# A change to a kernel

A Trainium2 kernel in Tile. Each change is traced through the code before it is run; then its result is given, and at the end why.

## The inputs

From the reference program:

~~~python
D_MODEL = 1024
BATCH = 1
SEQ = 256
DEPTH = 1
CONV_DIM = 512
CONV_GROUPS = 8
CONV_K = 3
HGRN_HEADS = 4
HGRN_DK = 128
HGRN_DV = 128
HGRN_FDIM = HGRN_HEADS * HGRN_DK
HGRN_VDIM = HGRN_HEADS * HGRN_DV
CHUNK = 32
N_BRANCH = 2
IN_COL_SIZES = (CONV_DIM, CONV_DIM, CONV_DIM,
                HGRN_FDIM, HGRN_FDIM, HGRN_FDIM, HGRN_VDIM, HGRN_VDIM,
                D_MODEL, D_MODEL)
IN_COLS = 3 * CONV_DIM + 3 * HGRN_FDIM + 2 * HGRN_VDIM + N_BRANCH * D_MODEL
N_EXPERTS = 32
TOP_K = 4
D_FF = D_MODEL
SWIGLU_ALPHA = 1.702
SWIGLU_LIMIT = 7.0
MOE_BLOCK = 256
DN_ALPHA = (2.0 * DEPTH) ** 0.25
DN_BETA = (8.0 * DEPTH) ** -0.25
LN_EPS = 1e-5
RMS_EPS = 1e-6
kernel_name = "hybrid_conv_hgrn2_moe_deepnorm_encoder"
_drawn_inputs = setup_inputs
def setup_inputs(seed: int = 0) -> dict:
    key = jax.random.key(seed)
    ks = jax.random.split(key, 20)
    f32 = jnp.float32
    def nrm(k, shape, s):
        return jax.random.normal(k, shape, f32) * s
    return {
        "x": nrm(ks[0], (BATCH, SEQ, D_MODEL), 1.0),
        "w_in": nrm(ks[1], (DEPTH, D_MODEL, IN_COLS), D_MODEL ** -0.5),
        "conv_w": nrm(ks[2], (DEPTH, CONV_K, CONV_DIM), CONV_K ** -0.5),
        "p_a": nrm(ks[3], (DEPTH, CONV_DIM, D_MODEL), CONV_DIM ** -0.5),
        "hgrn_lb_logits": nrm(ks[4], (2, DEPTH + 1, HGRN_FDIM), 0.3),
        "hgrn_norm_w": 1.0 + nrm(ks[5], (DEPTH, HGRN_VDIM), 0.02),
        "p_b": nrm(ks[6], (DEPTH, HGRN_VDIM, D_MODEL), HGRN_VDIM ** -0.5),
        "w_o": nrm(ks[7], (DEPTH, D_MODEL, D_MODEL), D_MODEL ** -0.5 * DN_BETA),
        "ln1_g": 1.0 + nrm(ks[8], (DEPTH, D_MODEL), 0.02),
        "ln1_b": nrm(ks[9], (DEPTH, D_MODEL), 0.02),
        "w_router": nrm(ks[10], (DEPTH, D_MODEL, N_EXPERTS), D_MODEL ** -0.5),
        "b_router": nrm(ks[11], (DEPTH, N_EXPERTS), 0.01),
        "w1": nrm(ks[12], (DEPTH, N_EXPERTS, D_MODEL, 2 * D_FF), D_MODEL ** -0.5),
        "b1": nrm(ks[13], (DEPTH, N_EXPERTS, 2 * D_FF), 0.01),
        "w2": nrm(ks[14], (DEPTH, N_EXPERTS, D_FF, D_MODEL), D_FF ** -0.5 * DN_BETA),
        "b2": nrm(ks[15], (DEPTH, N_EXPERTS, D_MODEL), 0.01),
        "ln2_g": 1.0 + nrm(ks[16], (DEPTH, D_MODEL), 0.02),
        "ln2_b": nrm(ks[17], (DEPTH, D_MODEL), 0.02),
    }
def setup_inputs(seed=0):
    import zlib
    import numpy as np
    out = dict(_drawn_inputs(seed))
    spreads = {}
    factors = {'hgrn_lb_logits': 5.659,
     'hgrn_norm_w': 8.0,
     'b_router': 3.28,
     'b1': 8.0,
     'b2': 8.0,
     'ln2_g': 2.857,
     'ln2_b': 2.874}
    for name, (base, spread) in spreads.items():
        noise = np.random.default_rng([zlib.crc32(name.encode()), seed]).standard_normal(out[name].shape)
        drawn = base * np.exp(spread * noise) if base else spread * noise
        out[name] = __import__('jax').numpy.asarray(drawn.astype(out[name].dtype))
    for name, factor in factors.items():
        out[name] = (out[name] * factor).astype(out[name].dtype)
    return out
~~~

## The kernel

This version passes the check below. Parts that the changes do not touch are left out, as marked.

~~~python
from contextlib import ExitStack
import concourse.bass as bass
import concourse.tile as tile
from concourse import mybir
from concourse._compat import with_exitstack
from concourse.bass import ds
from concourse.masks import make_identity
F32 = mybir.dt.float32
BF16 = mybir.dt.bfloat16
I32 = mybir.dt.int32
U32 = mybir.dt.uint32
F32R = mybir.dt.float32r
AF = mybir.ActivationFunctionType
OP = mybir.AluOpType
AX = mybir.AxisListType
P = 128
T = 256
NT = T // P
DM = 1024
NK = DM // P
CONV = 512
NH = 4
CH = 32
NCH = T // CH
NE = 32
TOPK = 4
DFF = 1024
CAP = 64
OFF = 1024.0
AHEAD = 400
NA, NB, NC_, ND = 4, 8, 4, 3
DN_ALPHA = 2.0 ** 0.25
LIMIT = 7.0
SW_ALPHA = 1.702
LN_EPS = 1e-5
RMS_EPS = 1e-6
@with_exitstack
def encoder(ctx: ExitStack, tc: tile.TileContext, x, w_in, conv_w, p_a, lbl, norm_w, p_b, w_o, ln1_g, ln1_b,
# ... lines 39 to 42 left out
    w_r, w1, b1, w2, b2 = w_r[0], w1[0], b1[0], w2[0], b2[0]
    out = out[0]
    mm = nc.tensor.matmul
    H2 = 2 * P
    const = ctx.enter_context(tc.tile_pool(name="const", bufs=1))
    psum = ctx.enter_context(tc.tile_pool(name="psum", bufs=4, space=bass.MemoryType.PSUM))
    chunks_a = ctx.enter_context(tc.tile_pool(name="chunks_a", bufs=NA, side="right"))
    mix_ctx = ExitStack()
    m1 = mix_ctx.enter_context(tc.tile_pool(name="operands", bufs=1))
    sp = mix_ctx.enter_context(tc.tile_pool(name="split", bufs=3))
    m2_ctx = ExitStack()
    mp = m2_ctx.enter_context(tc.tile_pool(name="mixer", bufs=1))
    hg_ctx = ExitStack()
    hp = hg_ctx.enter_context(tc.tile_pool(name="hgrn", bufs=1, side="right"))
    def bank(tag, name):
        return psum.tile([P, 512], F32, name=name, tag=tag)
    def rows_chunk(src, k, pool=chunks_a, cuts=1):
        ck = pool.tile([P, 2048], F32, name="ck")
        if k == 1:
            nc.sync.dma_start(ck, src)
            return ck
        v, src = ck.rearrange("p (k f) -> p k f", k=k), src.rearrange("(k p) f -> p k f", p=P)
        for i in range(cuts):
            ks = slice(i * k // cuts, (i + 1) * k // cuts)
            nc.sync.dma_start(v[:, ks], src[:, ks])
        return v
    xs = const.tile([P, NT, DM], F32, name="xs")
    nc.sync.dma_start(xs[:, 0, :], x[0:P, :])
    nc.sync.dma_start(xs[:, 1, :], x[P:T, :])
    xh = m1.tile([P, NK, T], F32R, name="xh", tag="xh")
    xl = m1.tile([P, NK, T], F32R, name="xl", tag="xl")
    yah = m1.tile([P, 4, T], F32R, name="yah", tag="yah")
    yal = m1.tile([P, 4, T], F32R, name="yal", tag="yal")
    ybh = m1.tile([P, 4, T], F32R, name="ybh", tag="ybh")
    ybl = m1.tile([P, 4, T], F32R, name="ybl", tag="ybl")
    NR = 64
    rows = mp.tile([NR, P], F32, name="rows")
# ... lines 80 to 86 left out
    ident = const.tile([P, P], F32, name="ident")
    make_identity(nc, ident)
    mhalf = const.tile([P, 2], F32, name="mhalf")
# ... lines 90 to 100 left out
    seg = mp.tile([P, 2 * T], F32, name="seg")
    nc.vector.memset(seg, 1.0)
    nc.vector.memset(seg.rearrange("p (c t) -> p c t", t=CH)[:, :, 0:1], 0.0)
    smask_f = mp.tile([P, 2, NT, CH], F32, name="smask_f")
# ... lines 105 to 111 left out
    smask = mp.tile([P, 2, NT, CH], U32, name="smask")
    nc.vector.tensor_copy(smask, smask_f)
    tri = const.tile([P, P], BF16, name="tri")
# ... lines 115 to 119 left out
    ones_sq = const.tile([P, P], BF16, name="ones_sq")
    nc.vector.memset(ones_sq, 1.0)
    iota_e = const.tile([P, NE], F32, name="iota_e")
    nc.gpsimd.iota(iota_e, pattern=[[1, NE]], base=0, channel_multiplier=0, allow_small_or_imprecise_dtypes=True)
    iota_s = const.tile([P, CAP], F32, name="iota_s")
    nc.gpsimd.iota(iota_s, pattern=[[1, CAP]], base=-int(OFF), channel_multiplier=0,
                   allow_small_or_imprecise_dtypes=True)
    ones_row = const.tile([1, P], F32, name="ones_row")
    nc.vector.memset(ones_row, 1.0)
    stack = const.tile([P, NE], F32, name="stack")
# ... lines 130 to 132 left out
    sel = const.tile([96, NE], BF16, name="sel")
# ... lines 134 to 136 left out
    cols = const.tile([P, NR], F32, name="cols")
# ... lines 138 to 142 left out
    lmax = mp.tile([P, 2, NH], F32, name="lmax")
    nc.vector.tensor_max(lmax, lg4[:, :, 0], lg4[:, :, 1])
    lex = mp.tile([P, 2, 2, NH], F32, name="lex")
# ... lines 146 to 148 left out
    lsum = mp.tile([P, 2, NH], F32, name="lsum")
    nc.vector.tensor_add(lsum, lex[:, :, 0], lex[:, :, 1])
    nc.vector.reciprocal(lsum, lsum)
    lb = mp.tile([P, 2, NH], F32, name="lb")
    nc.vector.tensor_mul(lb, lex[:, :, 0], lsum)
    oml = mp.tile([P, 2, NH], F32, name="oml")
    nc.vector.tensor_scalar(oml, lb, -1.0, 1.0, op0=OP.mult, op1=OP.add)
    def mm3(dst, st, mv, start, stop):
        for i, (a, b) in enumerate(((0, 0), (0, 1), (1, 0))):
            mm(dst, st[a], mv[b], start=start and i == 0, stop=stop and i == 2, skip_group_check=True)
    def two_parts(hi, lo, src, eng):
        nc.scalar.copy(hi, src)
        eng.tensor_tensor(lo, src, hi, op=OP.subtract)
    qT = mp.tile([P, NH, T], F32, name="qT", tag="qT")
    gwT = mp.tile([P, NH, T], F32, name="gwT")
    sg = mp.tile([P, 4, 2, 2, T], F32, name="sg")
    vm = hp.tile([P, NT, 2, 4, P], F32, name="vm")
    nc.gpsimd.memset(vm, 0.0)
    dgs = []
    for i in range(2):
        dg = hp.tile([P, NT, P], F32, name=f"dg{i}")
        nc.gpsimd.memset(dg, 0.0)
        dgs.append(dg)
    mxh = mxl = None
    op_, held = [], []
    steps = []
    later = []
    def add_step(src, shape, products, after=None, tiles=None):
        steps.append((src, shape, products, after, tiles))
    parts = {}
    def split(n):
        src, shape, _, _, tiles = steps[n]
        src = src()
        if tiles:
            hi, lo = tiles()
        else:
            hi = sp.tile([P] + shape, F32R, name="hi")
            lo = sp.tile([P] + shape, F32R, name="lo")
        nc.scalar.copy(hi, src)
        (nc.gpsimd if n % 4 == 3 else nc.vector).tensor_tensor(lo, src, hi, op=OP.subtract)
        parts[n] = (hi, lo)
    tasks = []
    def run(first, last):
        for n in range(first, last):
            if n + 2 < len(steps):
                split(n + 2)
            todo, later[:] = later[:], []
            for f in todo:
                f()
            _, _, products, after, _ = steps[n]
            w = parts.pop(n)
            for i in range(2):
                products(w, i)
                if i and after:
                    later.append(after)
                for t in list(tasks):
                    if n + i / 2 >= t[0] and next(t[1], "end") == "end":
                        tasks.remove(t)
    def project(c0, after, natural=False):
        state = {}
        def half(h):
            def src():
                if h == 0:
                    state["ck"] = rows_chunk(w_in[:, c0:c0 + H2], NK, cuts=2 if c0 == 1536 else 1)
                return state["ck"][:, h * 4:h * 4 + 4, :]
            def products(w, i):
                if h == 0 and i == 0:
                    state["ps"] = bank("a", "pj").rearrange("p (i f) -> p i f", i=2)
                pv = state["ps"]
                s = slice(i * P, (i + 1) * P)
                for k4 in range(4):
                    k = h * 4 + k4
                    st, sp_ = h == 0 and i == 0 and k4 == 0, k == NK - 1
                    if natural:
                        mm3(pv[:, i, :], (xh[:, k, s], xl[:, k, s]), (w[0][:, k4, :], w[1][:, k4, :]), st, sp_)
                    else:
                        mm3(pv[:, i, :], (w[0][:, k4, s], w[1][:, k4, s]), (xh[:, k, :], xl[:, k, :]), st, sp_)
            return src, products
        for h in range(2):
            src, products = half(h)
            add_step(src, [4, H2], products, (lambda: after(state["ps"])) if h else None)
    sig, vs, fac = {}, {}, {}
    def got_q(p):
        def f(ps):
            hs = slice(2 * p, 2 * p + 2)
            nc.scalar.activation(qT[:, hs, :], ps, AF.Sigmoid)
            later.append(lambda: nc.vector.tensor_mul(qT[:, hs, :], qT[:, hs, :], ps))
        return f
    def got_f(p, d):
        def f(ps):
            if d == 0:
                sig[p] = hp.tile([P, 2, 2, T], F32, name="s", tag="s", bufs=3)
            nc.scalar.activation(sig[p][:, d], ps, AF.Sigmoid)
        return f
    def got_i(p):
        def f(ps):
            vs[p] = hp.tile([P, NT, 2, P], F32, name="v", bufs=2)
            nc.vector.tensor_copy(vs[p], ps.rearrange("p n (h e) -> p n h e", h=2))
        return f
    def factors(p):
        s = sig[p]
        for d in range(2):
            for h2 in range(2):
                h = 2 * p + h2
                nc.vector.tensor_scalar(s[:, d, h2], s[:, d, h2], oml[:, d, h:h + 1], lb[:, d, h:h + 1], op0=OP.mult,
                                        op1=OP.add)
        yield
        lf = hp.tile([P, 2, 2, T], F32, name="lf")
        nc.scalar.activation(lf, s, AF.Ln)
        kk = hp.tile([P, 2, 2, T], F32, name="kk")
        nc.gpsimd.tensor_scalar(kk, s, -1.0, 1.0, op0=OP.mult, op1=OP.add)
        yield
        b = hp.tile([P, 2, 2 * T], F32, name="b")
        lff = lf.rearrange("p d h t -> p d (h t)")
        nc.vector.tensor_tensor_scan(b[:, 0, :], seg, lff[:, 0, :], 0.0, op0=OP.mult, op1=OP.add)
        nc.vector.tensor_tensor_scan(b[:, 1, ::-1], seg, lff[:, 1, ::-1], 0.0, op0=OP.mult, op1=OP.add)
        yield
        p0, nchk = b.ap[0], 2 * NCH
        b4 = b.rearrange("p d (c t) -> p d c t", t=CH)
        bref = bass.AP(tensor=b.tensor, offset=b.offset + CH // 2 - 1, ap=[p0, [2 * T + 1, 2], [CH, nchk], [0, CH]])
        blast = bass.AP(tensor=b.tensor, offset=b.offset + CH - 1, ap=[p0, [2 * T - CH + 1, 2], [CH, nchk], [0, CH]])
        qt = hp.tile([P, 2, 2, T], F32, name="qt")
        kt = hp.tile([P, 2, 2, T], F32, name="kt")
        kd = hp.tile([P, 2, 2, T], F32, name="kd")
        flat = lambda z: z.rearrange("p d h t -> p (d h t)")
        four = lambda z: z.rearrange("p d h (c t) -> p d (h c) t", t=CH)
        xx = hp.tile([P, 2, 2, T], F32, name="xx", tag="s", bufs=3)
        nc.vector.tensor_tensor(four(xx), b4, bref, op=OP.subtract)
        nc.gpsimd.tensor_tensor(four(kd), blast, b4, op=OP.subtract)
        yield
        qb = qT[:, None, 2 * p:2 * p + 2, :].to_broadcast([P, 2, 2, T])
        nc.scalar.activation(flat(qt), flat(xx), AF.Exp)
        yield
        nc.scalar.activation(flat(kt), flat(xx), AF.Exp, scale=-1.0)
        nc.vector.tensor_mul(qt, qt, qb)
        yield
        nc.scalar.activation(flat(kd), flat(kd), AF.Exp)
        nc.vector.tensor_mul(kt, kt, kk)
        yield
        eb, qp = lf, xx
        nc.scalar.activation(flat(eb), b.rearrange("p d t -> p (d t)"), AF.Exp)
        nc.gpsimd.tensor_tensor(kd, kd, kk, op=OP.mult)
        yield
        nc.gpsimd.tensor_tensor(qp, eb, qb, op=OP.mult)
        for c4 in range(4):
            r = slice(c4 * CH, (c4 + 1) * CH)
            nc.vector.tensor_copy(vm[r, :, :, c4, :], vs[p][r])
        fac[p] = (qt, kt, kd, qp, eb)
        yield
    def head(h):
# ... lines 299 to 312 left out
        cf = hp.tile([P, 2, NT, CH], F32, name="cf", bufs=2)
        nc.gpsimd.memset(cf, 0.0)
        yield
        kn = hp.tile([P, 2, NT, P], F32, name="kn", bufs=2)
        nc.scalar.copy(kn, kv4)
        nc.vector.copy_predicated(cf, smask, sc)
        for c4 in range(4):
            r = slice(c4 * CH, (c4 + 1) * CH)
            nc.vector.tensor_add(dg[r, :, r], cf[r, 0], cf[r, 1])
        yield
        S = hp.tile([P, 2, NCH, P], F32, name="S")
        for i in range(2):
            kvp = []
            for d in range(2):
                tt = i if d == 0 else 1 - i
                kvp.append(bank("b", "kvp").rearrange("p (c e) -> p c e", c=4))
                mm(kvp[d], kn[:, d, tt, :], vm[:, tt, h2, :, :], start=True, stop=True)
            yield
            for n in range(4 * i, min(4 * i + 4, NCH - 1)):
                for d in range(2):
                    step = 1 if d == 0 else -1
                    c = (0 if d == 0 else NCH - 1) + step * n
                    if n == 0:
                        nc.vector.tensor_copy(S[:, d, c + step, :], kvp[d][:, c % 4, :])
                    else:
                        last = c * CH + (CH - 1 if d == 0 else 0)
                        nc.vector.scalar_tensor_tensor(S[:, d, c + step, :], S[:, d, c, :],
                                                       eb[:, d, h2, last:last + 1], kvp[d][:, c % 4, :], op0=OP.mult,
# ... lines 341 to 343 left out
        for tt in range(NT):
            mm(o[:, tt, :], dg[:, tt, :], v[:, tt, h2, :], start=True, stop=False, skip_group_check=True)
            todo = [(d, tt * 4 + c4) for d in range(2) for c4 in range(4)
                    if (d, tt * 4 + c4) not in ((0, 0), (1, NCH - 1))]
            for d, c in todo:
                c4 = c % 4
# ... lines 350 to 352 left out
        yb = hp.tile([P, NT, P], F32, name="yb", bufs=2)
        ss = hp.tile([P, NT], F32, name="ss", bufs=2)
# ... lines 355 to 358 left out
        rs = hp.tile([P, NT], F32, name="rs", bufs=2)
        nc.gpsimd.tensor_tensor(rs, ss, mhalf[:, 0:NT], op=OP.pow)
        yield
        for tt in range(NT):
            nc.vector.tensor_scalar(yb[:, tt, :], o[:, tt, :], rs[:, tt:tt + 1], None, op0=OP.mult)
        yield
        tp = bank("b", "ytp")
# ... lines 366 to 373 left out
    def got_c(p):
        def f(ps):
            cz[p] = (mp.tile([P, 2, T], F32, name="cc"), mp.tile([P, 2, T + 2], F32, name="z"))
            nc.scalar.copy(cz[p][0], ps)
            nc.gpsimd.memset(cz[p][1][:, :, 0:1], 0.0)
            nc.gpsimd.memset(cz[p][1][:, :, T + 1:T + 2], 0.0)
        return f
    def got_h(p):
        def f(ps):
            cc, z = cz[p]
            nc.vector.tensor_mul(z[:, :, 1:T + 1], cc, ps)
            def conv():
                for i in range(2):
                    j = 2 * p + i
                    nc.vector.tensor_scalar(cc[:, i], z[:, i, 0:T], taps[:, 0, j:j + 1], None, op0=OP.mult)
                    for n in (1, 2):
                        nc.vector.scalar_tensor_tensor(cc[:, i], z[:, i, n:n + T], taps[:, n, j:j + 1], cc[:, i],
                                                       op0=OP.mult, op1=OP.add)
            later.append(conv)
        return f
    def got_b(p):
        def f(ps):
            cc, z = cz[p]
            nc.vector.tensor_mul(cc, cc, ps)
            later.append(lambda: two_parts(yah[:, 2 * p:2 * p + 2, :], yal[:, 2 * p:2 * p + 2, :], cc, nc.gpsimd))
        return f
    def got_g(p):
        def f(ps):
            hs = slice(2 * p, 2 * p + 2)
            nc.scalar.activation(gwT[:, hs, :], ps, AF.Sigmoid)
            def silu():
                for i in range(2):
                    h = 2 * p + i
                    nc.vector.scalar_tensor_tensor(gwT[:, h, :], gwT[:, h, :], nw[:, h:h + 1], ps[:, i, :],
                                                   op0=OP.mult, op1=OP.mult)
            later.append(silu)
        return f
    def got_gate(q, i):
        return lambda ps: nc.scalar.activation(sg[:, q, i], ps, AF.Sigmoid)
    wr = const.tile([P, NK, NE], F32, name="wr")
    br_col = mp.tile([NE, 1], F32, name="br_col")
    bsp = const.tile([96, 3 * DM], BF16, name="bsp")
    rrow = const.tile([P, 2, NE], F32, name="rrow")
    def load_small():
        nc.sync.dma_start(wr, w_r.rearrange("(k p) e -> p k e", p=P))
        nc.sync.dma_start(br_col, b_r.rearrange("a e -> e a"))
        yield
    def biases():
        for i, src in enumerate((b1[:, 0:DM], b1[:, DM:2 * DM], b2)):
            bf = mp.tile([96, DM], F32, name="bf", tag="qT")
            dst = bsp[:, i * DM:(i + 1) * DM]
            for r in range(3):
                nc.sync.dma_start(bf[r * NE:(r + 1) * NE, :], src)
            yield
            yield
            nc.scalar.copy(dst, bf)
            yield
            for r in range(1, 3):
                for q in range(r, 3):
                    s = slice(q * NE, (q + 1) * NE)
                    nc.gpsimd.tensor_tensor(bf[s], bf[s], dst[s], op=OP.subtract)
                    yield
                    nc.scalar.copy(dst[s], bf[s])
            yield
    def router_constants():
        gb = cols[:, 32:48].rearrange("p (i k) -> p k i", i=2)
        pe_ = bank("b", "pe_")
        for k in range(NK):
            g = slice(k % 4 * NE, (k % 4 + 1) * NE)
            mm(pe_[g, 0:2], wr[:, k, :], gb[:, k, :], start=k < 4, stop=k >= 4)
        yield
        nc.vector.tensor_tensor(wr, wr, g1c[:, :, None].to_broadcast([P, NK, NE]), op=OP.mult)
        rcol = mp.tile([P, 2], F32, name="rcol")
        nc.vector.tensor_copy(rcol, pe_[:, 0:2])
        nc.vector.tensor_add(rcol[0:NE, 1:2], rcol[0:NE, 1:2], br_col)
        yield
        pr_ = bank("b", "pr_")
        for i in range(2):
            mm(pr_[:, i * NE:(i + 1) * NE], rcol[:, 1 - i:2 - i].to_broadcast([P, P]), stack, start=True, stop=True)
        yield
        nc.vector.tensor_copy(rrow, pr_[:, 0:2 * NE].rearrange("p (i e) -> p i e", i=2))
        yield
    def branch(q, i):
        w, yh, yl = ((p_a, yah, yal), (p_b, ybh, ybl))[i]
        state = {}
        def src():
            if q % 2 == 0:
                branch_ck[i] = rows_chunk(w[:, q // 2 * 512:(q // 2 + 1) * 512], 4)
            return branch_ck[i][:, :, (q % 2) * H2:(q % 2 + 1) * H2]
        def products(wp, jj):
            if jj == 0:
                state["ps"] = bank("a", "ab").rearrange("p (i t) -> p i t", i=2)
            s = slice(jj * P, (jj + 1) * P)
            for k in range(4):
                mm3(state["ps"][:, jj, :], (wp[0][:, k, s], wp[1][:, k, s]), (yh[:, k, :], yl[:, k, :]),
                    jj == 0 and k == 0, k == 3)
        def after():
            nc.vector.tensor_mul(sg[:, q, i], sg[:, q, i], state["ps"])
            if i:
                def mix():
                    nc.vector.tensor_tensor(sg[:, q, 0], sg[:, q, 0], sg[:, q, 1], op=OP.add)
                    two_parts(mxh[:, 2 * q:2 * q + 2, :], mxl[:, 2 * q:2 * q + 2, :], sg[:, q, 0], nc.vector)
                mix()
        add_step(src, [4, H2], products, after)
    branch_ck = {}
    def out_step(k):
        def src():
            if k % 2 == 0:
                branch_ck["o"] = rows_chunk(w_o[k * P:(k + 2) * P, :], 2)
            return branch_ck["o"][:, k % 2, :]
        def products(w, tt):
            if k >= 4:
                if tt:
                    held.append((k, w))
                return
            if k == 0 and tt == 0:
                op_.extend([bank("b", f"op{n}{i}") for i in range(2)] for n in range(NT))
            for i in range(2):
                c, s = slice(i * 512, (i + 1) * 512), slice(tt * P, (tt + 1) * P)
                mm3(op_[tt][i], (mxh[:, k, s], mxl[:, k, s]), (w[0][:, c], w[1][:, c]), k == 0, False)
        tiles = None
        if k >= 6:
            tags = ("yah", "yal") if k == 6 else ("ybh", "ybl")
            tiles = lambda: [m1.tile([P, 1024], F32R, name=f"wo{k}{i}", tag=t) for i, t in enumerate(tags)]
        add_step(src, [1024], products, None, tiles)
    for p in range(2):
        project(1536 + p * H2, got_q(p))
        for d in range(2):
            project(2048 + d * 512 + p * H2, got_f(p, d))
        project(3072 + p * H2, got_i(p), natural=True)
        project(512 + p * H2, got_c(p))
        project(1024 + p * H2, got_h(p))
        project(p * H2, got_b(p))
        project(3584 + p * H2, got_g(p))
    for q in range(4):
        for i in range(2):
            project(4096 + i * DM + q * H2, got_gate(q, i))
    n_in = len(steps)
    for q in range(4):
        for i in range(2):
            branch(q, i)
    n_br = len(steps)
    for k in range(NK):
        out_step(k)
    tasks += [[3, load_small()], [7, factors(0)], [12, head(0)], [13, head(1)], [23, factors(1)], [28, head(2)],
              [29, head(3)], [34, biases()], [44, router_constants()]]
    ENG = {mybir.EngineType.PE, mybir.EngineType.Activation, mybir.EngineType.DVE, mybir.EngineType.Pool}
    with tc.manual_schedule(engines=ENG):
        split(0)
        split(1)
        run(0, 36)
    hg_ctx.close()
    rt = ctx.enter_context(tc.tile_pool(name="routing", bufs=1, side="right", reuse_waits="tile"))
    chunks_b = ctx.enter_context(tc.tile_pool(name="chunks_b", bufs=NB, side="right", reuse_waits="tile"))
    with tc.manual_schedule(engines=ENG):
        run(36, n_in)
        mxh = m1.tile([P, NK, T], F32R, name="mxh", tag="xh")
        mxl = m1.tile([P, NK, T], F32R, name="mxl", tag="xl")
        run(n_in, n_br + 4)
        assert not tasks
    m2_ctx.close()
    chunks_c = ctx.enter_context(tc.tile_pool(name="chunks_c", bufs=NC_, side="right", reuse_waits="tile"))
    run(n_br + 4, n_br + NK)
    def wo_part(tt, i, part):
        c, s = slice(i * 512, (i + 1) * 512), slice(tt * P, (tt + 1) * P)
        for k, w in part:
            mm3(op_[tt][i], (mxh[:, k, s], mxl[:, k, s]), (w[0][:, c], w[1][:, c]), False, k == NK - 1)
    def moe_tile(n):
        shape, dt, bufs = {"g": ([P, 512], F32, 1), "s": ([P, 512], F32, 2), "a": ([P, 512], F32, 1),
                           "aT": ([P, 4, P], F32, 2), "ys": ([P, 2, 512], F32, 1), "gT": ([P, 2, NT, P], F32, 2),
                           "br": ([1, 512], F32, 1), "gated": ([P, NT, 3, CAP], F32, 1), "xg": ([P, NK, 2 * CAP], F32, 2),
                           "oneh": ([P, NT, 2, CAP], F32, 2)}[n]
        return (rt if n in ("xg", "oneh") else ep).tile(shape, dt, name=n, tag=n, bufs=bufs)
    def norm_factors(stats, tag):
        mv = rt.tile([P, 2], F32, name=f"mv{tag}")
        nc.vector.bn_aggr(mv, stats)
        ve = rt.tile([P, 1], F32, name=f"ve{tag}")
        nc.vector.tensor_scalar(ve, mv[:, 1:2], LN_EPS, None, op0=OP.add)
        rs = rt.tile([P, 1], F32, name=f"rs{tag}")
        nc.gpsimd.tensor_tensor(rs, ve, mhalf[:, 0:1], op=OP.pow)
        return mv[:, 0:1], rs
    zn = xs
    msk = rt.tile([P, NT, NE], BF16, name="msk")
    mx = rt.tile([P, NT, 8], F32, name="mx")
    oh = rt.tile([P, NT * TOPK, NE], F32, name="oh")
    pos = const.tile([P, NT, NE], F32, name="pos")
    oneh0 = moe_tile("oneh")
    g0 = [None, None]
    def gather0(tt, ks=range(NK)):
        for k in ks:
            if tt == 0 and k % 4 == 0:
                g0[k // 4] = bank("b", f"g0{k}")
            mm(g0[k // 4][:, k % 4 * P:(k % 4 + 1) * P], zn[:, tt, k * P:(k + 1) * P],
               oneh0[:, tt].rearrange("p e s -> p (e s)"), start=tt == 0 and k % 4 == 0, stop=tt == 1,
               skip_group_check=True)
    def route(tt):
        hT = rt.tile([P, NK, P], F32, name="hT", tag="xg", bufs=2)
        st = rt.tile([P, 2, 6], F32, name=f"st1{tt}")
# ... lines 572 to 586 left out
        nm = rt.tile([P, 2], F32, name=f"nm{tt}")
        nc.vector.tensor_scalar(nm[:, 0:1], mu, -1.0, None, op0=OP.mult)
        yield
        rp = bank("a", "rp")
# ... lines 591 to 593 left out
        r4 = rt.tile([P, P], F32, name="r4")
# ... lines 595 to 599 left out
        lg = rt.tile([P, NE], F32, name="lg")
# ... lines 601 to 605 left out
        ix = rt.tile([P, 8], U32, name="ix")
        nc.vector.max(mx[:, tt, :], lg)
        nc.vector.max_index(ix, mx[:, tt, :], lg)
        ixf = rt.tile([P, TOPK], F32, name="ixf")
        nc.vector.tensor_copy(ixf, ix[:, 0:TOPK])
        oht = oh[:, tt * TOPK:(tt + 1) * TOPK, :]
        nc.vector.tensor_tensor(oht, iota_e[:, None, :].to_broadcast([P, TOPK, NE]),
                                ixf[:, :, None].to_broadcast([P, TOPK, NE]), op=OP.is_equal)
        with nc.allow_low_precision("zeros and ones"):
            nc.vector.tensor_reduce(msk[:, tt, :], oht.rearrange("p k e -> p e k"), axis=AX.X, op=OP.add)
        yield
# ... lines 617 to 620 left out
        nc.vector.tensor_copy(pos[:, tt, :], pp)
        nc.vector.tensor_tensor(oneh0[:, tt], iota_s[:, None, :].to_broadcast([P, 2, CAP]),
                                pos[:, tt, 0:2, None].to_broadcast([P, 2, CAP]), op=OP.is_equal)
        yield
    with tc.manual_schedule(engines={mybir.EngineType.PE, mybir.EngineType.DVE}):
        r0, r1 = route(0), route(1)
        wo_part(0, 0, held)
        wo_part(0, 1, held[:2])
        next(r0)
        next(r0)
        wo_part(0, 1, held[2:])
        wo_part(1, 0, held[:2])
        next(r0)
        wo_part(1, 0, held[2:3])
        next(r0)
        wo_part(1, 0, held[3:])
        next(r0)
        wo_part(1, 1, held[:3])
        next(r1)
        next(r0)
        wo_part(1, 1, held[3:])
        next(r1)
        gather0(0, range(4))
        next(r1)
        gather0(0, range(4, NK))
        for _ in range(3):
            next(r1)
        gather0(1)
    def gathered(gp, xg, kk):
        for k4 in range(4):
            k = 4 * kk + k4
            src = gp[:, k4 * P:(k4 + 1) * P]
            if kk:
                nc.scalar.activation(xg[:, k, :], src, AF.Identity, bias=b1c[:, k:k + 1], scale=g1c[:, k:k + 1])
            else:
                nc.vector.tensor_scalar(xg[:, k, :], src, g1c[:, k:k + 1], b1c[:, k:k + 1], op0=OP.mult, op1=OP.add)
    mix_ctx.close()
    ep = ctx.enter_context(tc.tile_pool(name="experts", bufs=1, reuse_waits="tile"))
    chunks_d = ctx.enter_context(tc.tile_pool(name="chunks_d", bufs=ND, side="right", reuse_waits="tile"))
    acc = ep.tile([P, NT, DM], F32, name="acc")
    xg0 = moe_tile("xg")
    for kk in range(2):
        gathered(g0[kk], xg0, kk)
    nxt = (oneh0, xg0)
    e4 = rt.tile([P, NT, TOPK], F32, name="e4")
    nc.vector.tensor_tensor(e4, mx[:, :, 0:TOPK], mx[:, :, 0:1].to_broadcast([P, NT, TOPK]), op=OP.subtract)
    nc.scalar.activation(e4, e4, AF.Exp)
    s4 = rt.tile([P, NT], F32, name="s4")
    nc.vector.tensor_reduce(s4, e4, axis=AX.X, op=OP.add)
    nc.vector.reciprocal(s4, s4)
    nc.vector.tensor_tensor(e4, e4, s4[:, :, None].to_broadcast([P, NT, TOPK]), op=OP.mult)
    nc.vector.tensor_tensor(oh, oh, e4.rearrange("p n k -> p (n k)")[:, :, None].to_broadcast([P, NT * TOPK, NE]),
                            op=OP.mult)
    gt = const.tile([P, NT, NE], F32, name="gt")
    nc.vector.tensor_reduce(gt, oh.rearrange("p (n k) e -> p n e k", n=NT), axis=AX.X, op=OP.add)
    gov = const.tile([P, NT, NE], F32, name="gov")
# ... lines 677 to 679 left out
        mm(cnt[0:1, 0:NE], ones_sq[:, 0:1], msk[:, tt, :], start=tt == 0, stop=tt == NT - 1)
    over = rt.tile([1, 2], F32, name="over")
    nc.vector.tensor_reduce(over[:, 0:1], cnt[0:1, 0:NE], axis=AX.X, op=OP.max)
    nc.vector.tensor_scalar(over[:, 1:2], over[:, 0:1], float(CAP), None, op0=OP.is_gt)
    over_i = const.tile([1, 1], I32, name="over_i")
    nc.vector.tensor_copy(over_i, over[:, 1:2])
    ring = [chunks_b] * NB + [chunks_c] * NC_ + [chunks_a] * NA + [chunks_d] * ND
    turn = [0]
    def slot():
        turn[0] += 1
        return ring[(turn[0] - 1) % len(ring)]
    def load_w1(e, pools=None):
        return [rows_chunk(w1[e, k * P:(k + 1) * P, :], 1, pools.pop(0) if pools else slot()) for k in range(NK)]
    def load_w2(e):
        return [rows_chunk(w2[e, 2 * q * P:(2 * q + 2) * P, :], 2, slot()) for q in range(4)]
    def row_b(cols_, half):
        ps = bank("b", "row_b")
        for k4 in range(4):
            k = half * 4 + k4
            mm(ps[:, k4 * P:(k4 + 1) * P], cols_[:, k:k + 1].to_broadcast([P, P]), ident, start=True, stop=True)
        return ps
    def gather(g):
        es = slice(2 * g, 2 * g + 2)
        oneh = moe_tile("oneh")
        nc.vector.tensor_tensor(oneh, iota_s[:, None, None, :].to_broadcast([P, NT, 2, CAP]),
                                pos[:, :, es, None].to_broadcast([P, NT, 2, CAP]), op=OP.is_equal)
        xg = moe_tile("xg")
        for kk in range(2):
            gp = bank("b", "gthp")
            for k4 in range(4):
                k = 4 * kk + k4
                for tt in range(NT):
                    mm(gp[:, k4 * P:(k4 + 1) * P], zn[:, tt, k * P:(k + 1) * P],
                       oneh[:, tt].rearrange("p e s -> p (e s)"), start=tt == 0, stop=tt == NT - 1)
            gathered(gp, xg, kk)
        return oneh, xg
    def scatter_weights(g, oneh):
        es = slice(2 * g, 2 * g + 2)
        gated = moe_tile("gated")
        nc.vector.tensor_tensor(gated[:, :, 0:2], oneh, gt[:, :, es, None].to_broadcast([P, NT, 2, CAP]), op=OP.mult)
        nc.vector.tensor_copy(gated[:, :, 2], gated[:, :, 0])
        tp = bank("b", "gtp").rearrange("p (o n t) -> p o n t", o=2, n=NT)
        for tt in range(NT):
            for o in range(2):
                nc.tensor.transpose(tp[:, o, tt, :], gated[:, tt, o:o + 2].rearrange("p e s -> p (e s)"), ident)
        gT = moe_tile("gT")
        nc.scalar.copy(gT, tp)
        return gT
    def swiglu(gl, ln):
        g, s, a = moe_tile("g"), moe_tile("s"), moe_tile("a")
        nc.vector.tensor_scalar(g, gl, LIMIT, None, op0=OP.min)
        nc.scalar.activation(s, g, AF.Sigmoid, scale=SW_ALPHA)
        nc.vector.tensor_scalar(a, ln, LIMIT, -LIMIT, op0=OP.min, op1=OP.max)
        nc.gpsimd.tensor_tensor(g, g, s, op=OP.mult)
        nc.vector.scalar_tensor_tensor(a, a, 1.0, g, op0=OP.add, op1=OP.mult)
        return a
    def bias_mm(dst, e, lo, n=512):
        mm(dst, sel[:, e:e + 1].to_broadcast([96, CAP]), bsp[:, lo:lo + n], start=True, stop=False)
    def first_layer(e, xg, c1):
        e2 = e % 2
        hb = [bank("a", f"hb{i}") for i in range(2)]
        for i in range(2):
            for ct in range(2):
                bias_mm(hb[i][ct * 64:(ct + 1) * 64, :], e, i * DFF + ct * 512)
        for k in range(NK):
            for i in range(2):
                for ct in range(2):
                    lo = i * DFF + ct * 512
                    mm(hb[i][ct * 64:(ct + 1) * 64, :], xg[:, k, e2 * CAP:(e2 + 1) * CAP], c1[k][:, lo:lo + 512],
                       start=False, stop=k == NK - 1)
        a = swiglu(hb[0], hb[1])
        tp = bank("a", "atp")
        for j in range(4):
            nc.tensor.transpose(tp[:, j * P:(j + 1) * P], a[:, j * P:(j + 1) * P], ident)
        aT = moe_tile("aT")
        nc.scalar.copy(aT, tp.rearrange("p (j s) -> p j s", j=4))
        return aT
    def second_bias(e, y):
        for half in range(2):
            ct = half ^ (e % 2)
            bias_mm(y[half][ct * 64:(ct + 1) * 64, :], e, 2 * DFF + half * 512)
    def second_layer(e, y, aT, c2):
        second_bias(e, y)
        for kt in range(NK):
            hh, j = kt // 4, kt % 4
            for half in range(2):
                ct = half ^ (e % 2)
                mm(y[half][ct * 64:(ct + 1) * 64, :], aT[:, j, hh * 64:(hh + 1) * 64],
                   c2[kt // 2][:, kt % 2, half * 512:(half + 1) * 512], start=False, stop=kt == NK - 1)
    def combine(g, y, gT):
# ... lines 770 to 772 left out
        for tt in range(NT):
            for half in range(2):
# ... lines 775 to 777 left out
                if g == 0:
                    nc.vector.tensor_copy(acc[:, tt, s], cb)
                else:
                    nc.vector.tensor_add(acc[:, tt, s], acc[:, tt, s], cb)
    LAST = NE // 2 - 1
    for g in range(LAST):
        if g:
            nxt = gather(g)
        oneh, xg = nxt
        gT = scatter_weights(g, oneh)
        y = [bank("b", f"y{i}") for i in range(2)]
        for e in (2 * g, 2 * g + 1):
            c1, c2 = load_w1(e), load_w2(e)
            aT = first_layer(e, xg, c1)
            second_layer(e, y, aT, c2)
        combine(g, y, gT)
        if g == 4:
            for i in range(2):
                s = slice(i * 512, (i + 1) * 512)
                g_b, b_b = row_b(g1c, i), row_b(b1c, i)
                for tt in range(NT):
                    t = moe_tile("ys")[:, tt, :]
                    nc.vector.tensor_tensor(t, zn[:, tt, s], g_b, op=OP.mult)
                    nc.vector.tensor_tensor(t, t, b_b, op=OP.add)
                    nc.vector.scalar_tensor_tensor(acc[:, tt, s], t, DN_ALPHA, acc[:, tt, s], op0=OP.mult, op1=OP.add)
    ea, eb_ = NE - 2, NE - 1
    early = [chunks_b] * NB + [chunks_c] * NC_ + [chunks_d] * ND
    c1a = load_w1(ea, early)
    n_early = min(len(early), NK)
    c1b = [rows_chunk(w1[eb_, k * P:(k + 1) * P, :], 1, early.pop(0)) for k in range(n_early)]
    more = nc.values_load(over_i[0:1, 0:1], min_val=0, max_val=1)
    with tc.If(more > 0):
        with tc.For_i(0, NE, 1) as e:
            gcol = ep.tile([P, NT, 1], F32, name="gcol")
            nc.vector.tensor_copy(gcol, gov[:, :, ds(e, 1)])
            def bias(src, lo, dst):
                r = moe_tile("br")
                nc.sync.dma_start(r, src[ds(e, 1), lo:lo + 512])
                mm(dst, ones_row, r, start=True, stop=False)
            for tt in range(NT):
                hT2 = rt.tile([P, NK, P], F32, name="hT2", tag="xg", bufs=2)
# ... lines 819 to 827 left out
                for k in range(NK):
                    ck = rows_chunk(w1[ds(e, 1), k * P:(k + 1) * P, :].rearrange("a p f -> (a p) f"), 1)
                    for i in range(4):
                        mm(hb[i], hT2[:, k, :], ck[:, i * 512:(i + 1) * 512], start=False, stop=k == NK - 1)
                aT2 = ep.tile([P, NK, P], F32, name="aT2", tag="ys")
# ... lines 833 to 841 left out
                for q in range(4):
                    ck = rows_chunk(w2[ds(e, 1), 2 * q * P:(2 * q + 2) * P, :].rearrange("a p f -> (a p) f"), 2)
                    for k2 in range(2):
                        for i in range(2):
                            mm(yb[i], aT2[:, 2 * q + k2, :], ck[:, k2, i * 512:(i + 1) * 512], start=False,
                               stop=q == 3 and k2 == 1)
                for i in range(2):
                    s = slice(i * 512, (i + 1) * 512)
                    nc.vector.scalar_tensor_tensor(acc[:, tt, s], yb[i], gcol[:, tt, :], acc[:, tt, s], op0=OP.mult,
                                                   op1=OP.add)
    turn[0] = NB + NC_
    oneh, xg = gather(LAST)
    gT = scatter_weights(LAST, oneh)
    y = [bank("b", f"y{i}") for i in range(2)]
    c1b += [rows_chunk(w1[eb_, k * P:(k + 1) * P, :], 1, slot()) for k in range(n_early, NK)]
    c2a = load_w2(ea)
    CW = 256
    c2b = []
    src = w2[eb_].rearrange("(k p) (h f) -> p k h f", p=P, h=2)
    for c in range(2):
        for kh in range(2):
            ck = slot().tile([P, 2048], F32, name="ck").rearrange("p (k h f) -> p k h f", k=4, h=2)
            for k2 in range(2):
                for half in range(2):
                    k = kh * 4 + k2 * 2
                    nc.sync.dma_start(ck[:, 2 * k2:2 * k2 + 2, half, :],
                                      src[:, k:k + 2, half, c * CW:(c + 1) * CW])
            c2b.append(ck)
    aTa = first_layer(ea, xg, c1a)
    aTb = first_layer(eb_, xg, c1b)
    g2_b, b2_b = (slot().tile([P, 2048], F32, name="ck")[:, 0:DM] for _ in range(2))
    for dst, cols_ in ((g2_b, g2c), (b2_b, b2c)):
        for i in range(2):
            nc.scalar.copy(dst[:, i * 512:(i + 1) * 512], row_b(cols_, i))
    second_layer(ea, y, aTa, c2a)
    st2 = [ep.tile([P, 4, 6], F32, name=f"st2{tt}") for tt in range(NT)]
    def last_layer(c):
        cs = slice(c * CW, (c + 1) * CW)
        for half in range(2):
            bias_mm(y[half][(1 - half) * 64:(2 - half) * 64, cs], eb_, 2 * DFF + half * 512 + c * CW, CW)
        for kt in range(NK):
            hh, j = kt // 4, kt % 4
            for half in range(2):
                ct = 1 - half
                mm(y[half][ct * 64:(ct + 1) * 64, cs], aTb[:, j, hh * 64:(hh + 1) * 64], c2b[2 * c + kt // 4][:, kt % 4, half, :],
                   start=False, stop=kt == NK - 1)
        ys = ep.tile([P, 2, CW], F32, name="ysc", tag="s", bufs=2)
        nc.scalar.copy(ys[:, 0, :], y[0][:, cs])
        nc.vector.tensor_copy(ys[:, 1, :], y[1][:, cs])
        return ys
    def last_combine(c, ys):
        cs = slice(c * CW, (c + 1) * CW)
        for tt in range(NT):
            cb = bank("b", "cbc").rearrange("p (h f) -> p h f", h=2)
            for half in range(2):
                mm(cb[:, half, :], gT[:, half, tt, :], ys[:, half, :], start=True, stop=True)
            av = acc[:, tt, :].rearrange("p (h f) -> p h f", h=2)[:, :, cs]
            nc.vector.tensor_add(av, av, cb)
            for half in range(2):
                nc.vector.bn_stats(st2[tt][:, 2 * c + half, :], av[:, half, :])
# ... lines 902 to 906 left out
    for tt, i in ((0, 0), (1, 1), (0, 1), (1, 0)):
# ... lines 908 to 910 left out
        if (tt, i) == (1, 1):
            nm2 = ep.tile([P, 1], F32, name="nm2")
# ... lines 913 to 915 left out
            nc.gpsimd.tensor_tensor(z, z, b2_b[:, s], op=OP.add)
        else:
            nc.vector.scalar_tensor_tensor(z, z, mu, g2_b[:, s], op0=OP.subtract, op1=OP.mult)
            nc.vector.scalar_tensor_tensor(z, z, rs, b2_b[:, s], op0=OP.mult, op1=OP.add)
        nc.sync.dma_start(out[tt * P:(tt + 1) * P, s], z)
_INS = ["x", "w_in", "conv_w", "p_a", "hgrn_lb_logits", "hgrn_norm_w", "p_b", "w_o", "ln1_g", "ln1_b",
        "w_router", "b_router", "w1", "b1", "w2", "b2", "ln2_g", "ln2_b"]
_OUTS = [((1, 256, 1024), "float32")]
def kernel(**inputs):
    import numpy as _np
    import concourse.bacc as _bacc
    import concourse.tile as _tile
    from concourse import mybir as _mybir
    from concourse.bass_utils import run_bass_kernel_spmd as _run
    nc = _bacc.Bacc("TRN2", target_bir_lowering=False, num_devices=1, dynamic_dma_scratch_size=1024)
    arrays, args = {}, []
    for name in _INS:
        a = _np.ascontiguousarray(inputs[name])
        arrays[f"in_{name}_dram"] = a
        args.append(nc.dram_tensor(f"in_{name}_dram", a.shape, _mybir.dt.from_np(a.dtype), kind="ExternalInput").ap())
    for i, (shape, dtype) in enumerate(_OUTS):
        dt = _mybir.dt.from_np(_np.dtype(dtype))
        args.append(nc.dram_tensor(f"out_{i}_dram", shape, dt, kind="ExternalOutput").ap())
# ... lines 939 to 944 left out
~~~

## The check

Each version is built for the chip and then run in the instruction-level simulator with its race detector on. The run must end, and the outputs must be finite and agree with the reference within bounds. A version can fail by a data race, a semaphore race, a deadlock, NaN or inf, wrong values, a read of memory that it has not written, or a refusal by the build. The simulator fills memory that was never written with NaN and refuses most reads of bytes that still belong to an earlier tile. Tile gives a tile its slot at its first write; tiles of one tag take their slots in the order in which the code first writes them, while other ready work may be reordered; a deadlock over slots is found when the kernel is built. The race detector takes semaphore waits and drains, with what follows from them, as order. Queue order serves between TensorE's matmuls and transposes, except in the row-tile case below; on another engine it does not order a compute instruction's write after an earlier compute instruction's read, whatever the distance. It also counts as data races, when nothing orders them, two engines on one PSUM bank and 32-partition quadrant, reads included; two matmuls from different row tiles of one tiling mode into one bank and quadrant; and two Pool instructions in which different Q7 cores both read or both write the same 16 partitions, the cores being counted from each operand's start partition. A wait on an engine's compute instruction covers its earlier compute instructions. Most reads of SBUF or PSUM bytes last written under another tensor's name are refused, padding included.

## Change 1, to the kernel above

~~~diff
--- before.py
+++ after.py
@@ -188,6 +188,18 @@
         (nc.gpsimd if n % 4 == 3 else nc.vector).tensor_tensor(lo, src, hi, op=OP.subtract)
         parts[n] = (hi, lo)
     tasks = []
+    ahead = []
+    pools = {"a": chunks_a}
+    ring = "b" * NB + "c" * NC_ + "a" * NA + "d" * ND
+    def chunk_order():
+        for i in range(NE * 12):
+            e, j = divmod(i, 12)
+            pool = pools[ring[i % len(ring)]]
+            if j < NK:
+                yield rows_chunk(w1[e, j * P:(j + 1) * P, :], 1, pool)
+            else:
+                yield rows_chunk(w2[e, 2 * (j - NK) * P:(2 * (j - NK) + 2) * P, :], 2, pool)
+    order = chunk_order()
     def run(first, last):
         for n in range(first, last):
             if n + 2 < len(steps):
@@ -196,13 +208,15 @@
             for f in todo:
                 f()
             _, _, products, after, _ = steps[n]
+            if 35 <= n and n % 2 and len(ahead) < NB + (NC_ if n >= n_br + 4 else 0):
+                ahead.append(next(order))
             w = parts.pop(n)
             for i in range(2):
                 products(w, i)
                 if i and after:
                     later.append(after)
                 for t in list(tasks):
-                    if n + i / 2 >= t[0] and next(t[1], "end") == "end":
+                    if n + i / 2 >= t[0] and (2 * n + i) % t[2] == 0 and next(t[1], "end") == "end":
                         tasks.remove(t)
     def project(c0, after, natural=False):
         state = {}
@@ -253,15 +267,18 @@
                 nc.vector.tensor_scalar(s[:, d, h2], s[:, d, h2], oml[:, d, h:h + 1], lb[:, d, h:h + 1], op0=OP.mult,
                                         op1=OP.add)
         yield
+        yield
         lf = hp.tile([P, 2, 2, T], F32, name="lf")
         nc.scalar.activation(lf, s, AF.Ln)
         kk = hp.tile([P, 2, 2, T], F32, name="kk")
         nc.gpsimd.tensor_scalar(kk, s, -1.0, 1.0, op0=OP.mult, op1=OP.add)
         yield
+        yield
         b = hp.tile([P, 2, 2 * T], F32, name="b")
         lff = lf.rearrange("p d h t -> p d (h t)")
         nc.vector.tensor_tensor_scan(b[:, 0, :], seg, lff[:, 0, :], 0.0, op0=OP.mult, op1=OP.add)
         nc.vector.tensor_tensor_scan(b[:, 1, ::-1], seg, lff[:, 1, ::-1], 0.0, op0=OP.mult, op1=OP.add)
+        yield
         yield
         p0, nchk = b.ap[0], 2 * NCH
         b4 = b.rearrange("p d (c t) -> p d c t", t=CH)
@@ -275,6 +292,7 @@
         xx = hp.tile([P, 2, 2, T], F32, name="xx", tag="s", bufs=3)
         nc.vector.tensor_tensor(four(xx), b4, bref, op=OP.subtract)
         nc.gpsimd.tensor_tensor(four(kd), blast, b4, op=OP.subtract)
+        yield
         yield
         qb = qT[:, None, 2 * p:2 * p + 2, :].to_broadcast([P, 2, 2, T])
         nc.scalar.activation(flat(qt), flat(xx), AF.Exp)
@@ -320,7 +338,7 @@
             r = slice(c4 * CH, (c4 + 1) * CH)
             nc.vector.tensor_add(dg[r, :, r], cf[r, 0], cf[r, 1])
         yield
-        S = hp.tile([P, 2, NCH, P], F32, name="S")
+        S = hp.tile([P, 2, NCH, P], F32, name="S", bufs=2)
         for i in range(2):
             kvp = []
             for d in range(2):
@@ -501,10 +519,15 @@
         for d in range(2):
             project(2048 + d * 512 + p * H2, got_f(p, d))
         project(3072 + p * H2, got_i(p), natural=True)
-        project(512 + p * H2, got_c(p))
-        project(1024 + p * H2, got_h(p))
-        project(p * H2, got_b(p))
-        project(3584 + p * H2, got_g(p))
+        if p == 0:
+            project(3584, got_g(0))
+            project(512, got_c(0))
+    project(1024, got_h(0))
+    project(0, got_b(0))
+    project(512 + H2, got_c(1))
+    project(1024 + H2, got_h(1))
+    project(H2, got_b(1))
+    project(3584 + H2, got_g(1))
     for q in range(4):
         for i in range(2):
             project(4096 + i * DM + q * H2, got_gate(q, i))
@@ -515,24 +538,24 @@
     n_br = len(steps)
     for k in range(NK):
         out_step(k)
-    tasks += [[3, load_small()], [7, factors(0)], [12, head(0)], [13, head(1)], [23, factors(1)], [28, head(2)],
-              [29, head(3)], [34, biases()], [44, router_constants()]]
-    ENG = {mybir.EngineType.PE, mybir.EngineType.Activation, mybir.EngineType.DVE, mybir.EngineType.Pool}
+    tasks += [[3, load_small(), 2], [7, factors(0), 1], [13.5, head(0), 1], [14, head(1), 1], [20.5, factors(1), 1],
+              [28, head(2), 1], [28.5, head(3), 1], [35, biases(), 2], [44, router_constants(), 2]]
+    ENG = {mybir.EngineType.SP, mybir.EngineType.PE, mybir.EngineType.Activation, mybir.EngineType.DVE, mybir.EngineType.Pool}
     with tc.manual_schedule(engines=ENG):
         split(0)
         split(1)
-        run(0, 36)
+        run(0, 35)
     hg_ctx.close()
     rt = ctx.enter_context(tc.tile_pool(name="routing", bufs=1, side="right", reuse_waits="tile"))
-    chunks_b = ctx.enter_context(tc.tile_pool(name="chunks_b", bufs=NB, side="right", reuse_waits="tile"))
+    pools["b"] = ctx.enter_context(tc.tile_pool(name="chunks_b", bufs=NB, side="right", reuse_waits="tile"))
     with tc.manual_schedule(engines=ENG):
-        run(36, n_in)
+        run(35, n_in)
         mxh = m1.tile([P, NK, T], F32R, name="mxh", tag="xh")
         mxl = m1.tile([P, NK, T], F32R, name="mxl", tag="xl")
         run(n_in, n_br + 4)
         assert not tasks
     m2_ctx.close()
-    chunks_c = ctx.enter_context(tc.tile_pool(name="chunks_c", bufs=NC_, side="right", reuse_waits="tile"))
+    pools["c"] = ctx.enter_context(tc.tile_pool(name="chunks_c", bufs=NC_, side="right", reuse_waits="tile"))
     run(n_br + 4, n_br + NK)
     def wo_part(tt, i, part):
         c, s = slice(i * 512, (i + 1) * 512), slice(tt * P, (tt + 1) * P)
@@ -656,7 +679,7 @@
                 nc.vector.tensor_scalar(xg[:, k, :], src, g1c[:, k:k + 1], b1c[:, k:k + 1], op0=OP.mult, op1=OP.add)
     mix_ctx.close()
     ep = ctx.enter_context(tc.tile_pool(name="experts", bufs=1, reuse_waits="tile"))
-    chunks_d = ctx.enter_context(tc.tile_pool(name="chunks_d", bufs=ND, side="right", reuse_waits="tile"))
+    pools["d"] = ctx.enter_context(tc.tile_pool(name="chunks_d", bufs=ND, side="right", reuse_waits="tile"))
     acc = ep.tile([P, NT, DM], F32, name="acc")
     xg0 = moe_tile("xg")
     for kk in range(2):
@@ -683,15 +706,14 @@
     nc.vector.tensor_scalar(over[:, 1:2], over[:, 0:1], float(CAP), None, op0=OP.is_gt)
     over_i = const.tile([1, 1], I32, name="over_i")
     nc.vector.tensor_copy(over_i, over[:, 1:2])
-    ring = [chunks_b] * NB + [chunks_c] * NC_ + [chunks_a] * NA + [chunks_d] * ND
     turn = [0]
     def slot():
         turn[0] += 1
-        return ring[(turn[0] - 1) % len(ring)]
-    def load_w1(e, pools=None):
-        return [rows_chunk(w1[e, k * P:(k + 1) * P, :], 1, pools.pop(0) if pools else slot()) for k in range(NK)]
+        return tail[(turn[0] - 1) % len(tail)]
+    def load_w1(e):
+        return [ahead.pop(0) if ahead else next(order) for _ in range(NK)]
     def load_w2(e):
-        return [rows_chunk(w2[e, 2 * q * P:(2 * q + 2) * P, :], 2, slot()) for q in range(4)]
+        return [ahead.pop(0) if ahead else next(order) for _ in range(4)]
     def row_b(cols_, half):
         ps = bank("b", "row_b")
         for k4 in range(4):
@@ -801,10 +823,9 @@
                     nc.vector.tensor_tensor(t, t, b_b, op=OP.add)
                     nc.vector.scalar_tensor_tensor(acc[:, tt, s], t, DN_ALPHA, acc[:, tt, s], op0=OP.mult, op1=OP.add)
     ea, eb_ = NE - 2, NE - 1
-    early = [chunks_b] * NB + [chunks_c] * NC_ + [chunks_d] * ND
-    c1a = load_w1(ea, early)
-    n_early = min(len(early), NK)
-    c1b = [rows_chunk(w1[eb_, k * P:(k + 1) * P, :], 1, early.pop(0)) for k in range(n_early)]
+    early = [pools[p] for p in "b" * NB + "c" * NC_ + "d" * ND]
+    n_early = min(len(early), 2 * NK)
+    c1 = [rows_chunk(w1[ea + i // NK, i % NK * P:(i % NK + 1) * P, :], 1, early[i]) for i in range(n_early)]
     more = nc.values_load(over_i[0:1, 0:1], min_val=0, max_val=1)
     with tc.If(more > 0):
         with tc.For_i(0, NE, 1) as e:
@@ -849,12 +870,12 @@
                     s = slice(i * 512, (i + 1) * 512)
                     nc.vector.scalar_tensor_tensor(acc[:, tt, s], yb[i], gcol[:, tt, :], acc[:, tt, s], op0=OP.mult,
                                                    op1=OP.add)
-    turn[0] = NB + NC_
+    tail = [chunks_a] * NA + early
     oneh, xg = gather(LAST)
     gT = scatter_weights(LAST, oneh)
     y = [bank("b", f"y{i}") for i in range(2)]
-    c1b += [rows_chunk(w1[eb_, k * P:(k + 1) * P, :], 1, slot()) for k in range(n_early, NK)]
-    c2a = load_w2(ea)
+    c1 += [rows_chunk(w1[ea + i // NK, i % NK * P:(i % NK + 1) * P, :], 1, slot()) for i in range(n_early, 2 * NK)]
+    c2a = [rows_chunk(w2[ea, 2 * q * P:(2 * q + 2) * P, :], 2, slot()) for q in range(4)]
     CW = 256
     c2b = []
     src = w2[eb_].rearrange("(k p) (h f) -> p k h f", p=P, h=2)
@@ -867,8 +888,8 @@
                     nc.sync.dma_start(ck[:, 2 * k2:2 * k2 + 2, half, :],
                                       src[:, k:k + 2, half, c * CW:(c + 1) * CW])
             c2b.append(ck)
-    aTa = first_layer(ea, xg, c1a)
-    aTb = first_layer(eb_, xg, c1b)
+    aTa = first_layer(ea, xg, c1[:NK])
+    aTb = first_layer(eb_, xg, c1[NK:])
     g2_b, b2_b = (slot().tile([P, 2048], F32, name="ck")[:, 0:DM] for _ in range(2))
     for dst, cols_ in ((g2_b, g2c), (b2_b, b2c)):
         for i in range(2):
~~~

### Trace

1. Hunks in order.
 - Setup: `ahead`, `pools`, a string `ring` and a generator `chunk_order` for w1/w2 chunks (tag `ck`).
 - `run`: takes one chunk on odd n from 35; tasks get a stride `t[2]`.
 - `factors`: four extra yields.
 - `S`: `bufs=2` (hgrn pool).
 - Projections reordered.
 - Task starts and strides changed; SP joins `ENG`; the first region ends at 35.
 - `chunks_b`, `chunks_c`, `chunks_d` become entries of `pools`.
 - `load_w1`/`load_w2` draw from `ahead` or `order`; `slot` uses `tail`.
 - Tail: `c1` replaces `c1a`/`c1b`; `tail = [chunks_a] * NA + early`.

2. Step numbers. Each project adds two steps.
 - q0 is 0-1, f0 is 2-5, i0 is 6-7, g0 is 8-9, c0 is 10-11.
 - q1 is 12-13, f1 is 14-17, i1 is 18-19.
 - h0 is 20-21, b0 is 22-23, c1 is 24-25, h1 is 26-27, b1 is 28-29, g1 is 30-31.
 - Gates are 32-47, so n_in=48, n_br=56, last step 63.
 The totals are unchanged. An `after` of step m runs at the start of m+1.

3. `factors` now has 13 yields, the work being at calls 1, 3, 5, 7 and 9-13.
 - For p=0 it starts at 7. `sig[0]` is complete at n=6 and `vs[0]` at 8. `fac[0]` is set at call 13, n=13.0. `head(0)` starts at 13.5, so the lookup is met.
 - For p=1 it starts at 20.5. `sig[1]` is complete at 18, `vs[1]` at 20, and the `qT` product at 15. `fac[1]` is set at 26.5 and `head(2)` starts at 28. Closed.

4. Does `lf` of p=1 deadlock against `eb = lf` of p=0? The single slot is rewritten at call 3, n=21.5. By then `head(1)`, started at 14, has had up to 15 earlier calls, and it was put ahead of `factors(1)` in the task list. Its `eb` reads lie with the two `kvp` rounds. The hidden head lines prevent an exact call number, but the visible yields put them near the middle. `xx` of p=1 is the fourth `s` tile, at 23.5; it takes the slot of `sig[0]`, last read at call 3 of `factors(0)`, n=8. `vm` is rewritten at 26.5, after the heads' readings. No later instruction is waited for.

5. Heads are now half a step apart. Does `S` or a `b` bank starve? `S` has two slots for two live heads; `cf`, `kn`, `yb`, `ss` and `rs` already have two. For `kvp`, with head A one call ahead of B: A holds two banks; at the next call A reads them and takes two for i=1, then B takes two, making four of four. If a hidden yield follows the recurrence, A has read before taking the next pair, so the total is no larger. The banks of the left-out opening of `head` cannot be counted; two per head would also give four.

6. Does `head` finish before `hg_ctx.close()`? `head(2)` gets 28.0 to 34.5, 14 calls; `head(3)` gets 28.5 to 34.5, 13 calls. Before the change `head(3)` got 14. Visible yields are six: `cf`, `dg`, `kvp` twice, `rs`, `yb`. The rest lie in left-out lines of `head`, so one call of slack is unresolved. After the `yb` scaling only the `ytp` tail follows, ending in ybh/ybl of another pool. This stays a residual risk.

7. Does a head read `gwT` early? g0's `silu` now runs at 11, ahead of `head(0)`. g1's `silu` runs at 33, as before, and `head(2)` still starts at 28. `head(3)` trails `head(2)` by a call, and both h=2 and h=3 are written by the same closure, so `head(3)` reads no earlier than `head(2)` relative to that write. Closed.

8. Conv tiles `cc` and `z` have one slot each. c0 is written at 12, h0 multiplies at 22, `conv` runs at 23, b0 multiplies at 24, `two_parts` at 25. c1's copy comes at 26, after the last reader. The second group runs 26, 28, 29, 30, 31; branches start at 48. Closed.

9. `ahead`: n=35, 37, ..., 49 give eight chunks, all pool b, opened before `run(35, n_in)`. The limit becomes 12 at n>=60, so 61 and 63 give c chunks; `pools["c"]` is opened before `run(n_br + 4, ...)`. `n_br` is assigned before any `run`. `pools["d"]` is first needed at index 16, in the expert loop.

10. SP under manual order: can a DMA wait for something behind it? Chunk DMAs reuse `chunks_a` slots whose split copies are traced earlier. The first b chunk waits for hgrn tiles whose accessors are traced before 35, subject to step 6. Every wait points backwards, so there is no cycle.

11. `biases`, stride 2, starts at 35 and takes seven calls per matrix, so it ends at its 22nd call, n=56, below 60. `bf` in tag `qT` follows the last `qT` read, at 26.5. `router_constants` runs 44-48, before the four `op` banks are taken at 56. `load_small` loads at n=3. `assert not tasks` holds.

12. Pool neighbours. Bias subtractions start at partitions 32 or 64 and fall at n=38-40, 45-47, 52-54. Split subtractions on Pool fall at n=37, 41, 45, 49, 53, 57 over all 128. At 41 the split follows the bias subtraction of 40 before ACT's copy that waits for it, so no visible wait separates different cores on partitions 64-95. The Trainium skill's GPSIMD page warns that consecutive Pool instructions are no barrier between cores when one reads what another wrote; here the bytes differ. The check's core rule is broader. With the old timing the same pair existed: bias at 36.5, split at 37.0, copy after it; and the opposite pair, split at 37 then bias at 39. So the change brings no new kind of pair, yet the printed lines do not themselves show an ordering wait. Residual.

13. Space. `S` adds 8192 bytes while hgrn lives. Visible sums: const about 18.4 KiB, chunks_a 32, operands 32, split 24, mixer about 31.8, hgrn 74880 bytes (73.1), total near 211 KiB. The expert phase, unchanged, sums chunks 152, const 18.4, routing near 12.5 and experts near 32, about 215 KiB, and already builds. The SBUF page gives 224 KiB active and the kernel asks for a small DMA scratch. Margin remains.

14. Expert loop: `load_w1(0)` pops eight, `load_w2(0)` pops two, then indices 10 and 11 come from `order`. Expert 1 takes a four times, d three times, then b. A middle trip, e=15, uses 180-191, matching divmod by 12. The last, e=29, uses 348-359; 360 of 384 are consumed. Shapes: w1 [128,2048], w2 view [128,2,1024], as `first_layer` and `second_layer` index them.

15. Tail: `n_early` = min(15,16) = 15. `c1[15]` and `c2a[0..2]` take the four a slots; `c2a[3]` takes b, displacing `c1[0]`; `c2b` displaces `c1[1..4]`; `g2_b`/`b2_b` displace `c1[5]` and `c1[6]`. All displaced chunks are read by `first_layer(ea, ...)`, whose operands `c1[:8]` are already loaded, so those waits resolve. `c1[8:]` stays until the second expert reads it. `tail` is bound before the first `slot()`.

16. Weighing. No certain fault was met. The riskiest new access is the first `chunks_b` write, at n=35 over hgrn memory; `reuse_waits="tile"` with all traced hgrn accessors earlier closes it, provided `head(3)` ends in 13 calls. Behind that stand the Pool pairs of step 12. The forecast is a pass.

Verdict before the run: it passes the check (chance of passing: 80 in 100).

### Result

The version passed the check.

## Why change 1 passed

A near version deadlocked:

~~~text
DeadlockException: Deadlock detected!
Tile S_790 (needed by I-811, InstTensorCopy from kernel.py::354) is waiting for a slot of tag 'S' (without tag= or offset=, a tile's tag is its name) of pool 'hgrn' (bufs=1); all of that tag's slots are held by S_753.
Tile ck_1164 (needed by I-1165, InstDMACopy from kernel.py::67) is waiting for a slot of tag 'ck' (without tag= or offset=, a tile's tag is its name) of pool 'chunks_a' (bufs=4); all of that tag's slots are held by ck_1018, ck_1089, ck_819, ck_941.
[cut]
~~~

From that version to this one:

~~~diff
--- before.py
+++ after.py
@@ -339,5 +339,5 @@
             nc.vector.tensor_add(dg[r, :, r], cf[r, 0], cf[r, 1])
         yield
-        S = hp.tile([P, 2, NCH, P], F32, name="S")
+        S = hp.tile([P, 2, NCH, P], F32, name="S", bufs=2)
         for i in range(2):
             kvp = []
@@ -540,5 +540,5 @@
         out_step(k)
     tasks += [[3, load_small(), 2], [7, factors(0), 1], [13.5, head(0), 1], [14, head(1), 1], [20.5, factors(1), 1],
-              [27, head(2), 1], [27.5, head(3), 1], [35, biases(), 2], [44, router_constants(), 2]]
+              [28, head(2), 1], [28.5, head(3), 1], [35, biases(), 2], [44, router_constants(), 2]]
     ENG = {mybir.EngineType.SP, mybir.EngineType.PE, mybir.EngineType.Activation, mybir.EngineType.DVE, mybir.EngineType.Pool}
     with tc.manual_schedule(engines=ENG):
~~~

The change brings paired heads closer: `head(0)` and `head(1)` started at 12 and 13, two calls apart since `run` resumes a task every half step; now they start at 13.5 and 14, one call apart.

`S` is first written by `nc.vector.tensor_copy(S[:, d, c + step, :], kvp[d][:, c % 4, :])` and is used again in the i=1 recurrence. One call apart, the second head writes its first `S` a call before the first head runs that recurrence, so the recurrence comes behind that write in VectorE's manual order. With one slot the write then waits for uses queued behind it. `bufs=2` gives each head a slot.

The near version lacks it, and its message says so: `S_790`, needed by an `InstTensorCopy`, waits while `S_753` holds the only slot of tag `S` in `hgrn`. That these are heads 0 and 1 is likely, not named. The waiting `ck_1164` is likely a consequence: its slots free only after splits queued behind the stuck copy. The near version also starts heads 2 and 3 at 27 and 27.5; neither edit alone was run.

In the kernel before the change one slot sufficed, and there the starts were two calls apart. The deciding rule is Tile's: a tile takes its slot at its first write, as the statement of the check says, and gives it up after all its accessors; the message shows only that the slot was still held.

The trace in hindsight. Step 5 decided it: it asked whether `S` starves with heads one call apart and closed on two slots for two live heads, though it did not work out the cycle that one slot would cause, and step 16 ranked the `chunks_b` write as riskier. Steps 5 and 6 rested partly on left-out lines of `head`. The pass settles that none of these fails the check: the calls of `head(3)` (step 6), the banks at the head's opening (step 5), the Pool pairs (step 12) and the space (step 13). Whether the Pool pairs of step 12 are ordered on a chip stays open.

To carry over. When generators under a manual schedule are started closer together, count the calls between one instance's first write of a tile and the other's last use, and check that the tag has a slot for each instance alive at once.
